# A change to a kernel

A Trainium2 kernel in raw Bass. Each change is traced through the code before it is run; then its result is given, and at the end why.

## The inputs

From the reference program:

~~~python
D_MODEL = 1024
BATCH = 1
SEQ = 128
DEPTH = 1
DEC_BATCH = 1
DEC_SEQ = 256
PAST_LEN = 128
GRID_W = 64
GLA_HEADS = 4
GLA_DK = 128
GLA_DV = 256
GLA_QK = GLA_HEADS * GLA_DK
GLA_VW = GLA_HEADS * GLA_DV
GLA_RANK = 16
GLA_TAU = 16.0
CHUNK = 64
DIFF_HEADS = 8
DIFF_DH = 64
DIFF_QK = DIFF_HEADS * 2 * DIFF_DH
DIFF_VW = DIFF_HEADS * 2 * DIFF_DH
Q_BLOCK = 128
ROPE_BASE = 10000.0
ROPE_AXIS_DIM = DIFF_DH // 2
N_EXPERTS = 16
EXPERT_FF = 2816
CAPACITY_FACTOR = 2
EPS = 1e-6
IN_SIZES = (GLA_QK, GLA_QK, GLA_VW, GLA_VW, GLA_RANK, GLA_RANK, DIFF_QK, DIFF_QK, DIFF_VW, D_MODEL, D_MODEL)
IN_WIDTH = 2 * GLA_QK + 2 * GLA_VW + 2 * GLA_RANK + 2 * DIFF_QK + DIFF_VW + 2 * D_MODEL
kernel_name = 'hybrid_gla_diffattn_ec_dit_step'
~~~

The reference program's inputs, by name, type and shape:

~~~text
x_prompt: float32 [1, 128, 1024]
x_sample: float32 [1, 256, 1024]
cache_diff_k: float32 [1, 1, 128, 8, 2, 64]
cache_diff_v: float32 [1, 1, 128, 8, 128]
state_gla_fwd: float32 [1, 1, 4, 128, 256]
state_gla_bwd: float32 [1, 1, 4, 128, 256]
c: float32 [1, 1024]
c_ctx: float32 [1024]
w_mod: float32 [1, 1024, 6144]
b_mod: float32 [1, 6144]
w_in: float32 [1, 1024, 8224]
w_alpha_f: float32 [1, 16, 512]
b_alpha_f: float32 [1, 512]
w_alpha_b: float32 [1, 16, 512]
b_alpha_b: float32 [1, 512]
gla_norm_g: float32 [1, 256]
w_proj_a: float32 [1, 1024, 1024]
lambda_q1: float32 [1, 64]
lambda_k1: float32 [1, 64]
lambda_q2: float32 [1, 64]
lambda_k2: float32 [1, 64]
subln_g: float32 [1, 128]
w_proj_b: float32 [1, 1024, 1024]
w_out: float32 [1, 1024, 1024]
ln1_g: float32 [1, 1024]
ln1_b: float32 [1, 1024]
w_router: float32 [1, 1024, 16]
w_exp_gate: float32 [1, 16, 1024, 2816]
w_exp_up: float32 [1, 16, 1024, 2816]
w_exp_down: float32 [1, 16, 2816, 1024]
ln2_g: float32 [1, 1024]
ln2_b: float32 [1, 1024]
~~~

## The kernel

This version passes the check below. Parts that the changes do not touch are left out, as marked.

~~~python
from collections import namedtuple
from contextlib import ExitStack
import numpy as np
import concourse.bass as bass
from concourse import mybir
ALU = mybir.AluOpType
ACT = mybir.ActivationFunctionType
AX = mybir.AxisListType
F32 = mybir.dt.float32
I32 = mybir.dt.int32
U32 = mybir.dt.uint32
F32R = mybir.dt.float32r
P = 128
D = 1024
KT = D // P
SEQ, DEC, PAST = 128, 256, 128
T = (SEQ + DEC) // P
NT = T * P
BANK = 512
GRID_W = 64
GH, DK, DV, RANK, CHUNK = 4, 128, 256, 16, 64
NCH = NT // CHUNK
GLA_TAU = 16.0
AH, DH = 8, 64
NKEY = NT + PAST
LAM_INIT = 0.8 - 0.6
ROPE_HALF = DH // 4
NE, FF = 16, 2816
CAP_C, CAP_L = 2 * SEQ // NE, 2 * DEC // NE
SLOT = 64
LAT0, CTX0, END0 = 0, CAP_L, CAP_L + CAP_C
# ... lines 32 to 37 left out
ORDER = (1, 2, 0)
# ... lines 39 to 45 left out
PAIR = [n % 2 for n in range(WO_FIRST)] + [2, 0]
# ... lines 47 to 58 left out
HALF_MAJOR = [(n, h) for h in range(2) for n in range(T)]
# ... lines 60 to 79 left out
J_PB = _out_jobs("pb", "pb", HALF_MAJOR)
# ... lines 81 to 89 left out
GLA_UPD = {0: [(0, 0), (0, 1), (1, 1), (1, 0)], 1: [(0, 2), (0, 3), (0, 4), (1, 5), (1, 4), (1, 3)]}
ATT_ITEMS = [(t, h) for t in range(T) for h in range(AH)]
F_HT, F_QT, F_KT, F_OA, F_OD = ((KT * f, KT) for f in range(5))
F_M, F_H2 = ((5 * KT + 2 * T * f, 2 * T) for f in range(2))
# ... lines 94 to 115 left out
QUARTER = 2 * FF
RING = 6 * QUARTER
FT = FF // (2 * P)
# ... lines 119 to 121 left out
FCH = [(0, 4), (4, 8), (8, 11)]
UNIT = T * D
WS0 = RING - WSLOTS * KT * BANK
def trunk_layer(nc, x_prompt, x_sample, cache_k, cache_v, st_f, st_b, c, c_ctx, w_mod, b_mod, w_in,
# ... lines 126 to 128 left out
    mods = nc.dram_tensor("mods", (2, 6, D), F32, kind="Internal").ap()
    with ExitStack() as ctx:
# ... lines 131 to 133 left out
        def sem(name):
            return ctx.enter_context(nc.semaphore(name))
# ... lines 136 to 149 left out
        X, H, O1, O2, O3, O4 = (sb(n, [P, UNIT]) for n in ("X", "H", "O1", "O2", "O3", "O4"))
# ... lines 151 to 154 left out
        banks = ctx.enter_context(nc.psum_tensor("banks", [P, 8, BANK], F32))
        ident = kf[:, 0:P]
# ... lines 157 to 159 left out
        def s(name, a=0, b=None):
            lo, hi = SM[name]
            return sm[:, lo + a:(lo + b if b is not None else hi)]
        def rows(t):
            return t.rearrange("p (t d) -> p t d", t=T)
        def reg(a, n):
            return ring[:, a:a + n]
# ... lines 167 to 185 left out
        x_r, xn = rows(X[:]), rows(O2[:])
# ... lines 187 to 210 left out
        SV = [B[:, i * 1536:(i + 1) * 1536].rearrange("p (u v) -> p u v", v=DV) for i in range(2)]
        eb = s("eb").rearrange("p (w c) -> p w c", w=2)
        o_a = rows(O1[:])
        qd, kd, vd = rows(O3[:]), rows(O4[:]), rows(O2[:])
        qT = cols(reg(0, UNIT))
        kT = reg(UNIT, AH * NKEY).rearrange("p (h n) -> p h n", n=NKEY)
        vc = reg(7168, D)
        kc = reg(8192, D)
        rope_tmps = [A[:, 1024 + i * 256:1280 + i * 256] for i in range(4)]
        pp = [[Dm[:, (i * 4 + q) * 384:(i * 4 + q + 1) * 384] for q in range(4)] for i in range(2)]
        o_d = rows(O3[:])
        ra, ga, gb = rows(E), rows(O4[:]), rows(reg(0, UNIT))
        merged = rows(reg(UNIT, UNIT))
# ... lines 224 to 234 stand in the diff
        r0 = 2 * D + KT * NE
        aff = O3[:, r0:r0 + T * NE].rearrange("p (t e) -> p t e", t=T)
        rst = O3[:, r0 + 48:r0 + 64]
        slots = O1[0:NE, D + 384:D + 512]
        gates = O1[0:NE, D + 512:D + 640]
        idxu = O1[0:NE, D + 640:D + 704].bitcast(U32)
        idxT, gateT = H[:, 704:720], H[:, 720:736]
        slot_bc = H[:, 1024:1024 + NE * SLOT].rearrange("p (e s) -> p e s", e=NE)
        g2s, l2g, l2b = (O1[:, i * D:(i + 1) * D] for i in range(3))
# ... lines 244 to 256 stand in the diff
            r = GLA_UPD[q][u][1] % 2
            n = sum(1 for w, ch in GLA_UPD[q][:u] if ch % 2 == r)
            b = 4 + r if n < 2 else 6 - 4 * r
            return banks[:, b, (n % 2) * DV:(n % 2 + 1) * DV]
# ... lines 261 to 297 left out
        job_done = sem("job_done")
        job_out = {"a": sem("job_copied_by_scalar"), "v": sem("job_copied_by_vector")}
        tb_done = sem("turned")
# ... lines 301 to 329 left out
        att_ocp = sem("att_outputs_copied")
        od_sq = sem("att_deviations")
        gates_on = sem("gates_on")
        oa_g = sem("gla_gated")
# ... lines 334 to 347 stand in the diff
        rt_aff = sem("router_probs")
        rt_tr = sem("router_probs_turned")
        rt_slots = sem("slots_ready")
        rt_lat = sem("latent_slots_ready")
# ... lines 352 to 355 left out
        rt_tt = sem("slots_turned")
        rt_cols = sem("slot_columns_ready")
        land_g = [sem(f"gate_quarter{i}_loaded") for i in range(4)]
        land_u = [sem(f"up_quarter{i}_loaded") for i in range(4)]
        land_d = [sem(f"down_group{i}_loaded") for i in range(4)]
        gate_used = sem("gate_quarters_used")
        up_used = sem("up_quarters_used")
# ... lines 363 to 370 stand in the diff
        hidt_cp = sem("hidden_turned_copied")
        y_cp = sem("expert_out_copied")
        comb_done = sem("combined")
        acc_done = sem("accumulated")
# ... lines 375 to 401 left out
        def wait_high_slot(eng, n):
            if n < 2:
                eng.wait_ge(mod0_used, 4 * n + 4)
            elif n == WO_FIRST:
                eng.wait_ge(job_done, J_PA[-1] + 1)
            else:
                eng.wait_ge(job_done, last_job_of(before_in_pair(n)[-1]) + 1)
        gate_v = [w_gate[0], w_up[0]]
        @block.sync
        def _(sp):
# ... lines 412 to 414 left out
            sp.dma_start(x_r[:, 0, :], x_prompt[0]).then_inc(ld_x[0], 16)
            sp.dma_start(x_r[:, 1:3, :], x_sample[0].rearrange("(t p) d -> p t d", p=P)).then_inc(ld_x[1], 16)
            for k in range(KT):
                sp.dma_start(wslot[k // 2].rearrange("p k n -> p (k n)")[:, k % 2 * 2 * D:(k % 2 + 1) * 2 * D],
                             w_mod[0, k * P:(k + 1) * P, 0:2 * D]).then_inc(ld_mod0[k], 16)
            sp.dma_start(wab, w_in[0].rearrange("(k p) n -> p k n", p=P)[:, :, C_AB:C_AB + 2 * RANK]).then_inc(ld_ab, 16)
            def load_chunk(n):
                if n < 2:
                    sp.wait_ge(mod0_used, 4 * n + 2)
                elif n == WO_FIRST:
                    sp.wait_ge(job_done, J_PA[-1] + 1)
                else:
                    sp.wait_ge(low_used, before_in_pair(n)[-1] + 1)
                dst = wslot[2 * PAIR[n]] if PAIR[n] < 2 else reg(4 * UNIT, KT * BANK).rearrange("p (k n) -> p k n", k=KT)
                sp.dma_start(dst, w_chunk(n)).then_inc(wsem[PAIR[n]], 16)
            def load_pieces(i0, i1):
                for i in range(i0, i1):
# ... lines 432 to 434 left out
                    sp.dma_start(piece[i % 2], w_mod[0, k * P:(k + 1) * P, 2 * D * (b + 1):2 * D * (b + 2)]).then_inc(ld_piece[i % 2], 16)
# ... lines 436 to 469 left out
            for q in range(2, 4):
                sp.wait_ge(gate_used, q - 1)
                load_quarter(1, q)
            for g in range(4):
                if g == 0:
                    sp.wait_ge(gate_used, 4)
                else:
                    sp.wait_ge(up_used, min(g, 2))
                down(0, g)
            with sp.Fori(1, NE) as e:
                for q, (used, n) in enumerate(((up_used, 1), (up_used, 0), (down_used, 3), (down_used, 2))):
                    sp.wait_ge(used, e * 4 - n)
                    sp.dma_start(quarter(q), gate_up(0, e, q)).then_inc(land_g[q], 16)
                for q, (used, n) in enumerate(((down_used, -1), (down_used, 0), (gate_used, 1), (gate_used, 2))):
                    sp.wait_ge(used, e * 4 + n)
                    sp.dma_start(quarter((4 + q) % 6), gate_up(1, e, q)).then_inc(land_u[q], 16)
                for g, (used, n) in enumerate(((gate_used, 4), (up_used, 1), (up_used, 2), (up_used, 2))):
                    sp.wait_ge(used, e * 4 + n)
                    down(e, g)
            for t in range(T):
                sp.wait_ge(f_ready, t + 1)
                dst = y_prompt[0] if t == 0 else y_sample[0, (t - 1) * P:t * P, :]
                sp.dma_start(dst, x_r[:, t, :]).then_inc(stored, 16)
# ... lines 493 to 496 left out
        def _(pool):
# ... lines 498 to 507 left out
            pool.dma_start(resetm, k_r[0:1].to_broadcast((P, NT))).then_inc(ld_small, 16)
# ... lines 509 to 511 left out
            for i, v in enumerate((lq1, lk1, lq2, lk2)):
                pool.dma_start(lamv[:, i * DH:(i + 1) * DH], v.to_broadcast((P, DH))).then_inc(ld_small, 16)
# ... lines 514 to 524 left out
            for h in range(GH):
                i = 2 * h
                pool.wait_ge(gla_s, 10 * h + 4)
                for w, dst in enumerate((new_f, new_b)):
                    pool.dma_start(dst[0, 0, h], SV[i % 2][:, 2 * w + 1, :]).then_inc(gla_st, 16)
# ... lines 530 to 538 left out
            pool.wait_ge(od_rs, 1)
            for t in range(T):
                v = o_d[:, t, :].rearrange("p (h v) -> p h v", h=AH)
                pool.tensor_tensor(v, v, s("eb", AH * t, AH * t + AH)[:, :, None].to_broadcast((P, AH, P)), ALU.mult).then_inc(od_g, 1)
# ... lines 543 to 567 stand in the diff
            pool.wait_ge(rt_all, 1)
            pool.dma_start(l2g, ln2_g.to_broadcast((P, D))).then_inc(ld_end, 16)
            pool.dma_start(l2b, ln2_b.to_broadcast((P, D))).then_inc(ld_end, 16)
        @block.tensor
        def _(pe):
            turned = [0]
            def batch(srcs):
                b = turned[0]
                if b >= 2:
                    pe.wait_ge(tb_out[b % 2], (b - 2) // 2 + 1)
                for i, src in enumerate(srcs):
                    x = pe.transpose(banks[:, 2 + b % 2, i * P:(i + 1) * P], src, ident)
                x.then_inc(tb_done, 1)
                turned[0] += 1
            def job(j, k0=0, k1=KT):
# ... lines 583 to 597 left out
                else:
                    a_hi, a_lo = {"pa": (oaT_high, oaT_low), "pb": (odT_high, odT_low),
                                  "wo": (mT_high, mT_low)}.get(kind, (hT_high, hT_low))
                    last = j == last_job_of(chunk)
# ... lines 602 to 623 left out
                if k1 == KT:
                    x.then_inc(job_done, 1)
# ... lines 626 to 642 left out
            pe.transpose(banks[:, 4, 0:16], crow_s, ident[0:16, 0:16]).then_inc(c_turned, 1)
# ... lines 644 to 698 left out
            def gla_out(i):
# ... lines 700 to 706 left out
                for a, t in enumerate(GLA_TILES[q]):
# ... lines 708 to 710 left out
                    pe.matmul(out, AS[i % 2][:, a, :], va[:, t, h * DV:(h + 1) * DV], start=True, stop=False,
                              skip_group_check=True)
# ... lines 713 to 800 left out
            def turn_half(src, n, b):
                t = ORDER[n]
                batch([src[:, t, k * P:(k + 1) * P] for k in range(4 * b, 4 * b + 4)])
            def turn_tile(src, n):
                for b in range(2):
                    turn_half(src, n, b)
            for n, j in enumerate(J_PB):
                job(j)
# ... lines 809 to 820 stand in the diff
                t = ORDER[n]
                pe.wait_ge(rt_aff, n + 1)
                pe.transpose(lat_probs[:, (t - 1) * P:t * P] if t else context_probs, aff[:, t, :], ident).then_inc(rt_tr, 1)
            wait_tile(pe, F_M, 0)
            job(J_WO[0])
            wait_job_copied(pe, J_PB[-1])
            turn_tile(merged, 2)
            job(J_WO[1])
            wait_tile(pe, F_M, 1)
            job(J_WO[2])
            job(J_WO[3])
# ... lines 832 to 873 stand in the diff
                                  start=True, stop=True)
                x.then_inc(rt_all, 1)
            def rows_so_far(ns):
                for n in ns:
# ... lines 878 to 914 stand in the diff
                wd = reg(DOWN0, FF // P * D).rearrange("p (i w d) -> p i w d", w=2, d=D)
# ... lines 916 to 921 stand in the diff
                            for w in range(2):
# ... lines 923 to 934 stand in the diff
            expert(NE - 1, last=True)
        def wait_turned(eng, b):
            eng.wait_ge(tb_done, b + 1)
        def family_copies(eng, f, copy, parity, beside=None):
            for k in range(parity, KT, 2):
                wait_turned(eng, f[0] + k)
                copy(k, banks[:, 2 + k % 2, :]).then_inc(tb_out[parity], 1)
                if beside:
                    beside(k)
        def tile_copy(eng, f, n, dst, copy, parity):
            t = ORDER[n]
            wait_turned(eng, f[0] + 2 * n + parity)
            copy(dst[:, 4 * parity:4 * parity + 4, t * P:(t + 1) * P],
                 banks[:, 2 + parity, :].rearrange("p (k n) -> p k n", n=P)).then_inc(tb_out[parity], 1)
        @block.scalar
        def _(act):
            steps = [0]
            def link(x):
                steps[0] += 1
                x.then_inc(a_chain, 1)
                act.wait_ge(a_chain, steps[0])
            def cp(out, in_, scale=1.0):
                return act.activation(out, in_, ACT.Copy, scale=scale)
            def job_copy(j):
                kind, chunk, i, half, who = JOBS[j]
                assert who == "a"
                act.wait_ge(job_done, j + 1)
# ... lines 962 to 964 left out
                else:
                    dst = {"va": va, "qd": qd, "kd": kd, "vd": vd, "ra": ra, "ga": ga, "gb": gb}[kind]
# ... lines 967 to 973 left out
            def split_high(n, k0=0, k1=KT):
# ... lines 975 to 977 left out
                for k in range(k0, k1):
                    cp(w_high_of(n, k), w_raw(n, k)).then_inc(w_high, 1)
# ... lines 980 to 1008 left out
            cp(modrow[0], banks[:, 6, :]).then_inc(mod_copied, 1)
# ... lines 1010 to 1074 left out
            for i in range(n + 2):
                if i < n:
                    exps(i)
                if 1 <= i <= n:
                    nk = 1 if ATT_ITEMS[i - 1][0] == 0 else 3
                    act.wait_ge(att_t, i)
                    cp(pp[(i - 1) % 2][3][:, 0:nk * P], banks[:, 6, 0:nk * P]).then_inc(att_tcp, 1)
# ... lines 1082 to 1090 left out
            act.activation(s("eb", 24, 48), s("eb", 0, 24), ACT.Sqrt, scale=1.0 / (2 * DH), bias=s("eps")).then_inc(od_sq, 1)
# ... lines 1092 to 1104 left out
            act.activation(O4[:], O4[:], ACT.Sigmoid).then_inc(gates_on, 1)
# ... lines 1106 to 1109 left out
            def merged_high(n):
                t = ORDER[n]
                for parity in range(2):
                    wait_turned(act, F_M[0] + 2 * n + parity)
                    cp(mT_high[:, 4 * parity:4 * parity + 4, t * P:(t + 1) * P],
                       banks[:, 2 + parity, :].rearrange("p (k n) -> p k n", n=P)).then_inc(mt_high, 1)
            for n in range(T):
                merged_high(n)
            def router_exps(n):
                t = ORDER[n]
                act.wait_ge(rt_max, n + 1)
                act.activation(aff[:, t, :], banks[:, 4 + t, 0:NE], ACT.Exp, bias=rst[:, 3 + t:4 + t],
                               accum_out=rst[:, 6 + t:7 + t]).then_inc(rt_exp, 1)
            def times_alpha(n):
                t = ORDER[n]
                act.activation(x_r[:, t, :], x_r[:, t, :], ACT.Copy, scale=ALPHA).then_inc(acc_done, 2)
            def x1_dev(n, m):
# ... lines 1127 to 1157 stand in the diff
            def expert(e):
                act.wait_ge(gate_used, e * 4 + 4)
                for b, (i0, i1) in enumerate(FCH):
                    act.activation(hid[:, i0 * P:i1 * P], banks[:, b, 0:(i1 - i0) * P], ACT.Silu).then_inc(silu_done, 1)
                for b, (i0, i1) in enumerate(FCH):
                    act.wait_ge(hidt_done, e * 3 + b + 1)
# ... lines 1164 to 1173 stand in the diff
        @block.vector
        def _(dve):
            steps = [0]
            def note(x):
                steps[0] += 1
                return x.then_inc(v_chain, 1)
            def settle():
                dve.wait_ge(v_chain, steps[0])
            def link(x):
                note(x)
                settle()
            def half_stats(t, w, src=x_r):
                bn = s("bn").rearrange("p (t w n) -> p t w n", t=T, n=6)
                note(dve.bn_stats(bn[:, t, w, :], src[:, t, w * BANK:(w + 1) * BANK]))
            def stats(t, src=x_r, ws=(0, 1)):
# ... lines 1189 to 1193 left out
            def rstd(t):
                link(dve.reciprocal(s("rstd", t, t + 1), s("std", t, t + 1)))
            def affine(dst, t, g, b, src=x_r, cs=slice(0, D)):
                link(dve.scalar_tensor_tensor(out=dst[:, t, cs], in0=src[:, t, cs], scalar=s("mv", 2 * t, 2 * t + 1), in1=g[:, cs],
                                              op0=ALU.subtract, op1=ALU.mult))
                return dve.scalar_tensor_tensor(out=dst[:, t, cs], in0=dst[:, t, cs], scalar=s("rstd", t, t + 1), in1=b[:, cs],
                                                op0=ALU.mult, op1=ALU.add)
            def job_copy(j):
                kind, chunk, i, half, who = JOBS[j]
                assert who == "v"
                dve.wait_ge(job_done, j + 1)
                b = banks[:, j % 2, :]
                cs = slice(half * BANK, (half + 1) * BANK)
# ... lines 1207 to 1224 left out
                else:
                    if kind == "ga":
                        dve.wait_ge(kv_stored, 32)
                    dst = {"vd": vd, "ra": ra, "ga": ga}[kind]
# ... lines 1229 to 1242 left out
            for t in range(T):
                dve.tensor_scalar(xn[:, t, :], x_r[:, t, :], s("mv", 2 * t, 2 * t + 1), s("rstd", t, t + 1),
                                  ALU.subtract, ALU.mult).then_inc(xn_ready, 1)
# ... lines 1246 to 1309 left out
            full = (P, GH * NCH, CHUNK)
# ... lines 1311 to 1334 left out
            def rope(key, half):
                src, jobs = {"q": (qd, J_QD), "k": (kd, J_KD)}[key]
                for t in (1, 2):
# ... lines 1338 to 1340 left out
                    cs = ropec[:, t - 1][:, None].to_broadcast((P, AH, 2, ROPE_HALF))
# ... lines 1342 to 1351 left out
            for i, (h, q) in enumerate(GLA_ITEMS):
# ... lines 1353 to 1369 left out
                for u, (w, ch) in enumerate(GLA_UPD[q]):
                    up = gla_up(q, u)
                    dst = SV[i % 2][:, u, :]
                    first = u % len([x for x in GLA_UPD[q] if x[0] == w]) == 0
# ... lines 1374 to 1392 left out
            def neg_max(i):
# ... lines 1394 to 1400 left out
                dve.tensor_scalar(s("nb", m, m + 2), s("mx", m, m + 2), -DH ** -0.5, None, ALU.mult).then_inc(att_nb, 1)
            def difference(i):
# ... lines 1403 to 1412 left out
                dve.scalar_tensor_tensor(out=pd, in0=p0, scalar=s("rs", m, m + 1), in1=p1, op0=ALU.mult,
                                         op1=ALU.add).then_inc(att_pd, 1)
# ... lines 1415 to 1428 left out
            for t in range(T):
                dve.tensor_tensor(o_a[:, t, :], o_a[:, t, :], ra[:, t, :], ALU.mult).then_inc(oa_g, 1)
            family_copies(dve, F_OA, lambda k, b: dve.tensor_scalar(oaT[:, k, :], b[:, 0:NT], s("gla_g", k % 2, k % 2 + 1), None, ALU.mult), 1,
                          lambda k: split(15, k - 1, k + 1))
            def split_columns(kind, k):
# ... lines 1434 to 1438 left out
                dve.tensor_tensor(low[:, k:k + 2, :], src[:, k:k + 2, :], high[:, k:k + 2, :].bitcast(F32),
                                  ALU.subtract).then_inc(o_split[kind], 1)
# ... lines 1441 to 1444 left out
            for n, j in enumerate(J_PA):
# ... lines 1446 to 1454 left out
            def merged_low(n):
                t = ORDER[n]
                for parity in range(2):
                    dve.wait_ge(mt_high, 2 * n + parity + 1)
                    ks = slice(4 * parity, 4 * parity + 4)
                    dve.tensor_tensor(mT_low[:, ks, t, :], banks[:, 2 + parity, :].rearrange("p (k n) -> p k n", n=P),
                                      mT_high[:, ks, t * P:(t + 1) * P].bitcast(F32), ALU.subtract).then_inc(tb_out[parity], 1)
# ... lines 1462 to 1470 stand in the diff
                    split(20)
                else:
                    merged_low(n - T - 1)
                    split(21, KT // 2 * (n - T - 1), KT // 2 * (n - T))
            dve.wait_ge(ld_x2, 32)
            def softmax_max(n):
                t = ORDER[n]
                dve.wait_ge(rt_log, n + 1)
                dve.tensor_reduce(rst[:, 3 + t:4 + t], banks[:, 4 + t, 0:NE], AX.X, ALU.max, negate=True).then_inc(rt_max, 1)
            def softmax_scale(n):
                t = ORDER[n]
                dve.wait_ge(rt_exp, n + 1)
                link(dve.reciprocal(rst[:, 9 + t:10 + t], rst[:, 6 + t:7 + t]))
                dve.tensor_scalar(aff[:, t, :], aff[:, t, :], rst[:, 9 + t:10 + t], None, ALU.mult).then_inc(rt_aff, 1)
            def layer_norms(n, between):
                t = ORDER[n]
                stats(t).then_inc(x1_var[0], 1)
                dve.wait_ge(x1_std[0], n + 1)
                rstd(t)
                link(affine(x_r, t, l1g, l1b))
# ... lines 1491 to 1493 left out
                rstd(t)
                dve.tensor_scalar(s("nmr", t, t + 1), s("mv", 2 * t, 2 * t + 1), s("rstd", t, t + 1), -1.0,
                                  ALU.mult, ALU.mult).then_inc(x1_ready, 1)
            def best(probs, s0, r, rounds):
                v = gates[:, s0 + 8 * r:s0 + 8 * r + 8]
                link(dve.max(v, probs))
                note(dve.max_index(idxu[:, s0 + 8 * r:s0 + 8 * r + 8], v, probs))
                settle()
                if r < rounds - 1:
                    link(dve.match_replace(probs, v, probs, -1.0))
# ... lines 1504 to 1510 stand in the diff
            note(dve.memset(slots, -1.0))
            note(dve.memset(gates, 0.0))
            t = ORDER[2]
# ... lines 1514 to 1536 stand in the diff
            best(lat_probs, LAT0, 1, CAP_L // 8)
            softmax_scale(2)
            best(lat_probs, LAT0, 2, CAP_L // 8)
            best(lat_probs, LAT0, 3, CAP_L // 8)
            dve.tensor_scalar(slots[:, LAT0:LAT0 + CAP_L], idxu[:, LAT0:LAT0 + CAP_L], float(SEQ), None, ALU.add).then_inc(rt_lat, 1)
            dve.wait_ge(rt_tr, 3)
            best(context_probs, CTX0, 0, CAP_C // 8)
            def first_selection(t):
                s0 = LAT0 if t else CTX0
                dve.tensor_scalar(sel[:, t, :], banks[:, 1, s0:s0 + CAP_L], iota_c[:, t:t + 1], None, ALU.is_equal).then_inc(sel_ready, 1)
# ... lines 1547 to 1549 left out
            best(context_probs, CTX0, 1, CAP_C // 8)
            dve.tensor_copy(slots[:, CTX0:CTX0 + CAP_C], idxu[:, CTX0:CTX0 + CAP_C]).then_inc(rt_ctx, 1)
            dve.wait_ge(rt_first, 2)
            first_selection(0)
            dve.wait_ge(rt_lat, 1)
# ... lines 1555 to 1565 stand in the diff
            def at(e):
# ... lines 1567 to 1574 stand in the diff
                    dve.wait_ge(rt_bc, 2)
                    for t in (1, 2, 0):
# ... lines 1577 to 1599 stand in the diff
            expert(NE - 1, last=True)
            sums = banks[:, 0:2 * T, :].rearrange("p (t w) n -> p t (w n)", t=T)
            dve.wait_ge(ld_end, 32)
            def final(t):
                dve.wait_ge(f_std, t + 1)
                rstd(t)
                affine(x_r, t, l2g, l2b, sums).then_inc(f_ready, 1)
            for t in range(T):
                dve.wait_ge(comb_done, 6 * (NE - 1) + 2 * t + 2)
# ... lines 1609 to 1633 left out
~~~

## The check

Each version is built for the chip and then run in the instruction-level simulator with its race detector on. The run must end, and the outputs must be finite and agree with the reference within bounds. A version can fail by a data race, a semaphore race, a deadlock, NaN or inf, wrong values, a read of memory that it has not written, or a refusal by the build. The simulator fills memory that was never written with NaN and refuses most reads of bytes that still belong to an earlier tile.

## Change 1, to the kernel above

~~~diff
--- before.py
+++ after.py
@@ -224,11 +224,13 @@
         oaT, odT = cols(E), cols(O2[:])
         mT_high, mT_low = cols(H_r[:]), O4_r[:].rearrange("p (t k n) -> p k t n", t=T, n=P)
         g1b = O1[:, 0:2 * D].rearrange("p (g d) -> p g d", g=2)
-        l1g, l1b = O1[:, 2 * D:3 * D], O2[:, 0:D]
-        sh2b = O2[:, D:3 * D].rearrange("p (g d) -> p g d", g=2)
-        sc2b = O3[:, 0:2 * D].rearrange("p (g d) -> p g d", g=2)
+        l1g, l1b = O1[:, 2 * D:3 * D], O3[:, 0:D]
+        wrg = O3[:, D:D + 2 * KT * NE].rearrange("p (g k e) -> p g k e", g=2, k=KT)
         wr = O3[:, 2 * D:2 * D + KT * NE].rearrange("p (k e) -> p k e", k=KT)
         iota_r = O3[:, 2560:2560 + NT]
+        sc2k, sc2n, sh2k, sh2n = (O3[:, 2944 + 16 * i:2960 + 16 * i].rearrange("p (g k) -> p g k", g=2) for i in range(4))
+        sc2x, sh2x = (O3[:, 3008 + 16 * i:3024 + 16 * i].rearrange("p (i w g) -> p i w g", i=4, w=2) for i in range(2))
+        sc2x_m, sh2x_m = (x.rearrange("p i w g -> p (i w) g") for x in (sc2x, sh2x))
         h2 = rows(O4[:])
         lat_probs, context_probs = banks[0:NE, 7, 0:DEC], banks[0:NE, 5, 0:SEQ]
         h2T = cols(H[:])
@@ -244,13 +246,13 @@
         hid = O2[:, 0:HALF]
         hidT = O2[:, HALF:2 * HALF].rearrange("p (i n) -> p i n", n=P)
         sel = O2[:, 2 * HALF:2 * HALF + T * CAP_L].rearrange("p (t s) -> p t s", t=T)
-        hid_cols = hid.rearrange("p (n i) -> p i n", i=FT)
-        h2_cols = O4[:].rearrange("p (t k n) -> p t k n", t=T, k=KT)
+        hid_cols = hid.rearrange("p (i n) -> p i n", i=FT)
         def h2_half(t, w):
-            return h2_cols[:, t, 4 * w:4 * w + 4, :]
-        def in_columns(row, w):
-            return row.rearrange("p (n k) -> p k n", k=KT)[:, 4 * w:4 * w + 4, :]
-        xeT = O3[:, BANK:2 * BANK].rearrange("p (k s) -> p k s", k=KT)
+            return h2[:, t, :].rearrange("p (n w k) -> p n w k", w=2, k=4)[:, :, w, :]
+        xe = O3[:, 0:BANK]
+        xe_cols = xe.rearrange("p (n k) -> p k n", k=4)
+        xeT = O3[:, BANK:2 * BANK].rearrange("p (m s) -> p m s", m=KT)
+        xeT_g = O3[:, BANK:2 * BANK].rearrange("p (m g s) -> p m g s", m=KT, g=2)
         yrow = O3[:, 2 * BANK:4 * BANK]
         selT = O3[:, 4 * BANK:4 * BANK + NT]
         def gla_up(q, u):
@@ -334,14 +336,13 @@
         od_rs = sem("att_norms")
         od_g = sem("att_normalised")
         bc_loaded = sem("broadcast_rows_loaded")
-        bc_late = sem("last_broadcast_rows_loaded")
         x1_var = [sem("x1_variances"), sem("h2_variances")]
         x1_std = [sem("x1_deviations"), sem("h2_deviations")]
         x1_ready = sem("x1_and_its_norms")
         h2_norm = sem("h2_normalised_by_scalar")
-        h2_scaled = sem("h2_halves_scaled")
+        h2_first = sem("last_h2_first_half")
         x_scaled = sem("x_scaled")
-        h2_ready = [sem(f"h2_tile{n}_ready") for n in range(T)]
+        mod2_cols = sem("second_mod_columns_ready")
         rt_log = sem("router_logits")
         rt_max = sem("router_neg_max")
         rt_exp = sem("router_exps")
@@ -363,8 +364,12 @@
         down_used = sem("down_groups_used")
         sel_ready = sem("selection_ready")
         selT_ready = sem("combination_ready")
-        xet_done = sem("expert_columns_done")
-        xet_cp = sem("expert_columns_copied")
+        xe_done = sem("expert_rows_gathered")
+        xe_cp = sem("expert_rows_copied")
+        xet_done = sem("expert_columns_turned")
+        xet_scaled = sem("expert_columns_scaled")
+        xet_cp = sem("expert_columns_ready")
+        up_block = sem("up_blocks_done")
         silu_done = sem("gate_silu")
         hid_done = sem("hidden_ready")
         hidt_done = sem("hidden_turned")
@@ -543,25 +548,16 @@
             pool.wait_ge(mod_stored, 16 * 8)
             pool.wait_ge(kv_stored, 32)
             pool.wait_ge(tb_done, F_OD[0] + F_OD[1])
+            pool.dma_start(l1g, ln1_g.to_broadcast((P, D))).then_inc(bc_loaded, 16)
+            pool.dma_start(l1b, ln1_b.to_broadcast((P, D))).then_inc(bc_loaded, 16)
             for g in range(2):
                 pool.dma_start(g1b[:, g, :], mods[g, 2:3].to_broadcast((P, D))).then_inc(bc_loaded, 16)
-                pool.dma_start(sc2b[:, g, :], mods[g, 4:5].to_broadcast((P, D))).then_inc(bc_loaded, 16)
-            pool.dma_start(l1g, ln1_g.to_broadcast((P, D))).then_inc(bc_loaded, 16)
-            pool.dma_start(wr, w_router[0].rearrange("(p k) e -> p k e", p=P)).then_inc(bc_loaded, 16)
+            pool.dma_start(wr, w_router[0].rearrange("(k p) e -> p k e", p=P)).then_inc(bc_loaded, 16)
             pool.dma_start(iota_r, k_r[1:2].to_broadcast((P, NT))).then_inc(bc_loaded, 16)
-            pool.wait_ge(job_done, J_PB[-1] + 1)
-            for g in range(2):
-                pool.dma_start(sh2b[:, g, :], mods[g, 3:4].to_broadcast((P, D))).then_inc(bc_late, 16)
-            pool.dma_start(l1b, ln1_b.to_broadcast((P, D))).then_inc(bc_late, 16)
-            for n in range(2):
-                t = ORDER[n]
-                g = min(t, 1)
-                pool.wait_ge(h2_norm, n + 1)
-                for w in range(2):
-                    dst = h2_half(t, w)
-                    pool.tensor_tensor(dst, dst, in_columns(sc2b[:, g, :], w), ALU.mult).then_inc(h2_scaled, 1)
-                    pool.wait_ge(h2_scaled, 2 * n + w + 1)
-                    pool.tensor_tensor(dst, dst, in_columns(sh2b[:, g, :], w), ALU.add).then_inc(h2_ready[n], 1)
+            for q, near, far in ((4, sc2k, sc2n), (3, sh2k, sh2n)):
+                pool.dma_start(near, mods[:, q].rearrange("g (p k) -> p g k", k=KT)).then_inc(bc_loaded, 16)
+                for g in range(2):
+                    pool.dma_start(far[:, g, :], mods[g, q].rearrange("(k p) -> p k", p=P)).then_inc(bc_loaded, 16)
             wait_job_copied(pool, J_WO[-1])
             for p0, g in ((0, 1), (CAP_L, 0), (SLOT, 1), (SLOT + CAP_L, 0)):
                 pool.dma_start(g2s[p0:p0 + 32], mods[g, 5:6].to_broadcast((32, D))).then_inc(ld_g2, 16)
@@ -809,12 +805,17 @@
                 if n > T:
                     wait_job_copied(pe, J_PB[n - 1])
                     turn_tile(merged, n - T - 1)
+            def shift_logits(n):
+                t = ORDER[n]
+                for k in range(KT):
+                    pe.matmul(banks[:, 4 + t, 0:NE], sh2n[:, min(t, 1), k:k + 1].to_broadcast((P, P)), wr[:, k, :],
+                              start=(k == 0), stop=False)
             def logits(n, b):
                 t = ORDER[n]
                 pe.wait_ge(tb_out[b], F_H2[0] // 2 + n + 1)
                 for k in range(4 * b, 4 * b + 4):
-                    x = pe.matmul(banks[:, 4 + t, 0:NE], h2T[:, k, t * P:(t + 1) * P], wr[:, k, :],
-                                  start=(k == 0), stop=(k == KT - 1))
+                    x = pe.matmul(banks[:, 4 + t, 0:NE], h2T[:, k, t * P:(t + 1) * P], wrg[:, min(t, 1), k, :],
+                                  start=False, stop=(k == KT - 1))
                 if b:
                     x.then_inc(rt_log, 1)
             def turn_probs(n):
@@ -832,42 +833,50 @@
             wait_tile(pe, F_M, 2)
             job(J_WO[4])
             job(J_WO[5])
-            pe.wait_ge(h2_ready[0], 2)
-            turn_tile(h2, 0)
+            pe.wait_ge(mod2_cols, 2)
+            for n in range(T):
+                shift_logits(n)
+            for n in range(2):
+                pe.wait_ge(h2_norm, n + 1)
+                turn_tile(h2, n)
+                for b in range(2):
+                    logits(n, b)
+            turn_probs(0)
+            pe.wait_ge(h2_first, 1)
+            turn_half(h2, 2, 0)
+            pe.wait_ge(h2_norm, 3)
+            turn_half(h2, 2, 1)
+            turn_probs(1)
             for b in range(2):
-                logits(0, b)
-            for n in (1, 2):
-                for b in range(2):
-                    pe.wait_ge(h2_ready[n], b + 1)
-                    turn_half(h2, n, b)
-                    if n == 2 and b:
-                        turn_probs(0)
-                    logits(n, b)
-            turn_probs(1)
+                logits(2, b)
             turn_probs(2)
             wait_job_copied(pe, J_WO[-1])
             def one_expert(e):
                 return ident[0:NE, e:e + 1].to_broadcast((NE, P))
-            def gather(k, ts):
-                s0 = k % 4 * SLOT + (LAT0 if ts[0] else CTX0)
+            def gather(ts):
                 for t in ts:
-                    x = pe.matmul(banks[:, 6 + k // 4, s0:s0 + CAP_L], h2_cols[:, t, k, :], sel[:, t, :],
-                                  start=(t == ts[0]), stop=(t == ts[-1]))
+                    s0 = LAT0 if t else CTX0
+                    for w in range(2):
+                        x = pe.matmul(banks[64 * w + s0:64 * w + s0 + CAP_L, 3, :], sel[:, t, :], h2_half(t, w),
+                                      start=(t < 2), stop=(t != 1))
                 return x
+            def turn_expert(n):
+                pe.wait_ge(xe_cp, n)
+                for i in range(4):
+                    x = pe.transpose(banks[:, 4, i * P:(i + 1) * P], xe_cols[:, i, :], ident)
+                x.then_inc(xet_done, 1)
             pe.wait_ge(rt_lat, 1)
             pe.matmul(banks[:, 1, 0:CAP_L], one_expert(0), slots[:, 0:CAP_L], start=True, stop=True).then_inc(rt_first, 1)
             pe.wait_ge(sel_ready, 2)
-            for k in range(KT):
-                gather(k, (1, 2))
+            gather((1, 2))
             pe.wait_ge(rt_ctx, 1)
             pe.matmul(banks[:, 1, CAP_L:SLOT], one_expert(0), slots[:, CAP_L:SLOT], start=True, stop=True).then_inc(rt_first, 1)
             pe.wait_ge(sel_ready, 3)
-            for k in range(KT):
-                x = gather(k, (0,))
-            x.then_inc(xet_done, 1)
+            gather((0,)).then_inc(xe_done, 1)
+            turn_expert(1)
             pe.wait_ge(rt_slots, 2)
-            pe.transpose(banks[:, 3, 0:NE], slots, ident[0:NE, 0:NE])
-            pe.transpose(banks[:, 3, NE:2 * NE], gates, ident[0:NE, 0:NE]).then_inc(rt_tt, 1)
+            pe.transpose(banks[:, 5, 0:NE], slots, ident[0:NE, 0:NE])
+            pe.transpose(banks[:, 5, NE:2 * NE], gates, ident[0:NE, 0:NE]).then_inc(rt_tt, 1)
             def broadcast_slots():
                 for e in range(NE):
                     x = pe.matmul(banks[:, 6 + e // 8, e % 8 * SLOT:(e % 8 + 1) * SLOT], one_expert(e), slots[:, 0:SLOT],
@@ -878,37 +887,62 @@
                     t, dc = divmod(n, 2)
                     pe.matmul(banks[:, n, :], ident, x_r[:, t, dc * BANK:(dc + 1) * BANK],
                               start=True, stop=False, skip_group_check=True)
+            def combine(e, ns):
+                for n in ns:
+                    t, dc = divmod(n, 2)
+                    if n >= 3:
+                        pe.wait_ge(acc_done, e * 6 + (6 + n - 2))
+                    pe.matmul(banks[:, 3 + n % 3, :], selT[:, t * P:(t + 1) * P], yrow[:, dc * BANK:(dc + 1) * BANK],
+                              start=True, stop=True).then_inc(comb_done, 1)
+            def block_products(m, q, kk, b):
+                w4 = reg(((4 * m + q) % 6) * QUARTER, QUARTER).rearrange("p (k n i w) -> p k w i n", k=2, i=FT, w=2)
+                k = 2 * q + kk
+                i0, i1 = FCH[b]
+                for w in range(2):
+                    x = pe.matmul(banks[64 * w:64 * w + 64, 3 * m + b, 0:(i1 - i0) * P].rearrange("p (i n) -> p i n", n=P),
+                                  xeT[:, 2 * (k % 4) + k // 4, :], w4[:, kk, w, i0:i1, :], start=(k == 0), stop=(k == KT - 1))
+                return x
             def expert(e, first=False, last=False):
-                if not first:
-                    pe.wait_ge(sel_ready, e * T + T)
-                    for k in range(KT):
-                        gather(k, (1, 2))
-                        x = gather(k, (0,))
-                    x.then_inc(xet_done, 1)
-                pe.wait_ge(xet_cp, 2 * e + 2)
+                pe.wait_ge(xet_cp, e + 1)
+                for q in range(4):
+                    pe.wait_ge(land_g[q], e * 16 + 16)
+                    for kk in range(2):
+                        for b in range(len(FCH)):
+                            x = block_products(0, q, kk, b)
+                    x.then_inc(gate_used, 1)
+                    if first:
+                        if q == 1:
+                            broadcast_slots()
+                    elif q == 0:
+                        pe.wait_ge(selT_ready, e)
+                        pe.wait_ge(y_cp, e * 2)
+                        combine(e - 1, range(3))
+                    elif q == 1:
+                        combine(e - 1, range(3, 6))
+                if first:
+                    pe.wait_ge(rt_cols, 2)
                 pe.wait_ge(acc_done, e * 6 + 6)
-                for m, (land, used) in enumerate(((land_g, gate_used), (land_u, up_used))):
-                    for q in range(4):
-                        pe.wait_ge(land[q], e * 16 + 16)
-                        w4 = reg(((4 * m + q) % 6) * QUARTER, QUARTER).rearrange("p (k m w) -> p k w m", k=2, w=2)
-                        for kk in range(2):
-                            k = 2 * q + kk
-                            for b, (i0, i1) in enumerate(FCH):
-                                for w in range(2):
-                                    x = pe.matmul(banks[64 * w:64 * w + 64, 3 * m + b, 0:(i1 - i0) * P],
-                                                  xeT[:, k, :],
-                                                  w4[:, kk, w, i0 * P:i1 * P], start=(k == 0), stop=(k == KT - 1))
-                        x.then_inc(used, 1)
-                    if first and m == 0:
-                        broadcast_slots()
-                        pe.wait_ge(rt_cols, 2)
-                pe.wait_ge(hid_done, e * 3 + 3)
+                for q in range(3):
+                    pe.wait_ge(land_u[q], e * 16 + 16)
+                    for kk in range(2):
+                        for b in range(len(FCH)):
+                            x = block_products(1, q, kk, b)
+                    x.then_inc(up_used, 1)
+                pe.wait_ge(land_u[3], e * 16 + 16)
+                for b in range(len(FCH)):
+                    for kk in range(2):
+                        x = block_products(1, 3, kk, b)
+                    x.then_inc(up_used if b == 2 else up_block, 1)
                 for b, (i0, i1) in enumerate(FCH):
+                    pe.wait_ge(hid_done, e * 3 + b + 1)
                     for i in range(i0, i1):
                         x = pe.transpose(banks[:, b, (i - i0) * P:(i - i0 + 1) * P], hid_cols[:, i, :], ident)
                     x.then_inc(hidt_done, 1)
                 if last:
                     rows_so_far(range(3, 6))
+                else:
+                    pe.wait_ge(sel_ready, e * T + 2 * T)
+                    gather((1, 0, 2)).then_inc(xe_done, 1)
                 pe.wait_ge(hidt_cp, e * 3 + 3)
                 if first:
                     pe.wait_ge(rt_bc, 2)
@@ -916,6 +950,8 @@
                 for g, (i0, i1) in enumerate(DOWN_GROUPS):
                     if last and g == 1:
                         rows_so_far(range(3))
+                    if g == 1 and not last:
+                        turn_expert(e + 2)
                     pe.wait_ge(land_d[g], e * 16 + 16)
                     for i in range(i0, i1):
                         for dc in range(2):
@@ -923,12 +959,13 @@
                                 x = pe.matmul(banks[64 * w:64 * w + 64, 6 + dc, :], hidT[:, i, 64 * w:64 * w + 64],
                                               wd[:, i, w, dc * BANK:(dc + 1) * BANK], start=(i == 0), stop=(i == FT - 1))
                     x.then_inc(down_used, 1)
-                pe.wait_ge(selT_ready, e + 1)
-                pe.wait_ge(y_cp, e * 2 + 2)
-                for t in range(T):
-                    for dc in range(2):
-                        pe.matmul(banks[:, 2 * t + dc, :], selT[:, t * P:(t + 1) * P], yrow[:, dc * BANK:(dc + 1) * BANK],
-                                  start=not last, stop=True, skip_group_check=last).then_inc(comb_done, 1)
+                if last:
+                    pe.wait_ge(selT_ready, e + 1)
+                    pe.wait_ge(y_cp, e * 2 + 2)
+                    for t in range(T):
+                        for dc in range(2):
+                            pe.matmul(banks[:, 2 * t + dc, :], selT[:, t * P:(t + 1) * P], yrow[:, dc * BANK:(dc + 1) * BANK],
+                                      start=False, stop=True, skip_group_check=True).then_inc(comb_done, 1)
             expert(0, first=True)
             with pe.Fori(1, NE - 1) as e:
                 expert(e)
@@ -1127,31 +1164,36 @@
                 t = ORDER[n]
                 act.wait_ge(x1_var[m], n + 1)
                 act.activation(s("std", t, t + 1), s("mv", 2 * t + 1, 2 * t + 2), ACT.Sqrt, bias=s("eps")).then_inc(x1_std[m], 1)
-            for n in range(2):
+            def normalised(n, cs=slice(0, D)):
                 t = ORDER[n]
-                x1_dev(n, 0)
-                x1_dev(n, 1)
                 act.wait_ge(x1_ready, n + 1)
-                act.activation(h2_cols[:, t], x_r[:, t, :].rearrange("p (n k) -> p k n", k=KT), ACT.Identity, scale=s("rstd", t, t + 1),
+                act.activation(h2[:, t, cs], x_r[:, t, cs], ACT.Identity, scale=s("rstd", t, t + 1),
                                bias=s("nmr", t, t + 1)).then_inc(h2_norm, 1)
+            x1_dev(0, 0)
+            x1_dev(0, 1)
+            normalised(0)
+            x1_dev(1, 0)
             for parity in range(2):
                 tile_copy(act, F_H2, 0, h2T, cp, parity)
+            x1_dev(1, 1)
+            normalised(1)
+            tile_copy(act, F_H2, 1, h2T, cp, 0)
             x1_dev(2, 0)
-            for parity in range(2):
-                tile_copy(act, F_H2, 1, h2T, cp, parity)
+            tile_copy(act, F_H2, 1, h2T, cp, 1)
             x1_dev(2, 1)
+            normalised(2, slice(BANK, D))
             router_exps(0)
-            for parity in range(2):
-                tile_copy(act, F_H2, 2, h2T, cp, parity)
             router_exps(1)
+            tile_copy(act, F_H2, 2, h2T, cp, 1)
             router_exps(2)
-            act.wait_ge(h2_norm, 2)
-            times_alpha(0)
-            times_alpha(1)
-            act.wait_ge(h2_ready[2], 2)
-            times_alpha(2)
-            act.wait_ge(xet_done, 1)
-            cp(xeT[:, 0:4, :], banks[:, 6, 0:4 * SLOT].rearrange("p (k s) -> p k s", s=SLOT)).then_inc(xet_cp, 1)
+            act.wait_ge(h2_norm, 3)
+            act.wait_ge(h2_first, 1)
+            for n in range(T):
+                times_alpha(n)
+            def rows_copied(n):
+                act.wait_ge(xe_done, n)
+                cp(xe, banks[:, 3, :]).then_inc(xe_cp, 1)
+            rows_copied(1)
             act.wait_ge(rt_all, 1)
             for w in range(2):
                 cp(slot_bc[:, 8 * w:8 * w + 8, :], banks[:, 6 + w, :].rearrange("p (e s) -> p e s", s=SLOT)).then_inc(rt_bc, 1)
@@ -1164,10 +1206,11 @@
                     act.activation(hidT[:, i0:i1, :], banks[:, b, 0:(i1 - i0) * P].rearrange("p (i n) -> p i n", n=P),
                                    ACT.Copy).then_inc(hidt_cp, 1)
             expert(0)
-            with act.Fori(1, NE) as e:
-                act.wait_ge(xet_done, e + 1)
-                act.activation(xeT[:, 0:4, :], banks[:, 6, 0:4 * SLOT].rearrange("p (k s) -> p k s", s=SLOT), ACT.Copy).then_inc(xet_cp, 1)
+            rows_copied(2)
+            with act.Fori(1, NE - 1) as e:
                 expert(e)
+                rows_copied(e + 2)
+            expert(NE - 1)
             for t in range(T):
                 act.wait_ge(f_var, t + 1)
                 act.activation(s("std", t, t + 1), s("mv", 2 * t + 1, 2 * t + 2), ACT.Sqrt, bias=s("eps")).then_inc(f_std, 1)
@@ -1462,9 +1505,14 @@
             for n, j in enumerate(J_PB):
                 job_copy(j)
                 if n == 0:
-                    dve.wait_ge(bc_loaded, 112)
+                    dve.wait_ge(bc_loaded, 192)
                     for g in range(2):
-                        note(dve.tensor_scalar(sc2b[:, g, :], sc2b[:, g, :], 1.0, None, ALU.add))
+                        note(dve.tensor_scalar(sc2n[:, g, :], sc2n[:, g, :], 1.0, None, ALU.add))
+                        dve.tensor_scalar(sc2x[:, :, :, 1 - g], sc2k[:, g, :].rearrange("p (w i) -> p i w", w=2), 1.0, None, ALU.add)
+                        dve.tensor_copy(sh2x[:, :, :, 1 - g], sh2k[:, g, :].rearrange("p (w i) -> p i w", w=2))
+                    settle()
+                    for g in range(2):
+                        dve.tensor_tensor(wrg[:, g], wr, sc2n[:, g, :, None].to_broadcast((P, KT, NE)), ALU.mult).then_inc(mod2_cols, 1)
                 elif n < T:
                     split(19, KT // 2 * (n - 1), KT // 2 * n)
                 elif n == T:
@@ -1504,7 +1552,6 @@
             job_copy(J_WO[0])
             merged_low(2)
             job_copy(J_WO[1])
-            dve.wait_ge(bc_late, 48)
             layer_norms(0, J_WO[2])
             job_copy(J_WO[3])
             layer_norms(1, J_WO[4])
@@ -1514,23 +1561,21 @@
             half_stats(t, 0)
             job_copy(J_WO[5])
             stats(t, ws=(1,)).then_inc(x1_var[0], 1)
+            softmax_max(0)
             dve.wait_ge(x1_std[0], 3)
             rstd(t)
             link(affine(x_r, t, l1g, l1b))
             stats(t).then_inc(x1_var[1], 1)
-            softmax_max(0)
+            softmax_max(1)
             dve.wait_ge(x1_std[1], 3)
             rstd(t)
-            g = min(t, 1)
-            for w in range(2):
-                dst = h2_half(t, w)
-                link(dve.scalar_tensor_tensor(out=dst, in0=in_columns(x_r[:, t, :], w), scalar=s("mv", 2 * t, 2 * t + 1),
-                                              in1=in_columns(sc2b[:, g, :], w), op0=ALU.subtract, op1=ALU.mult))
-                dve.scalar_tensor_tensor(out=dst, in0=dst, scalar=s("rstd", t, t + 1), in1=in_columns(sh2b[:, g, :], w),
-                                         op0=ALU.mult, op1=ALU.add).then_inc(h2_ready[2], 1)
+            dve.tensor_scalar(s("nmr", t, t + 1), s("mv", 2 * t, 2 * t + 1), s("rstd", t, t + 1), -1.0,
+                              ALU.mult, ALU.mult).then_inc(x1_ready, 1)
+            dve.tensor_scalar(h2[:, t, 0:BANK], x_r[:, t, 0:BANK], s("mv", 2 * t, 2 * t + 1), s("rstd", t, t + 1),
+                              ALU.subtract, ALU.mult).then_inc(h2_first, 1)
             softmax_scale(0)
-            softmax_max(1)
             softmax_scale(1)
+            tile_copy(dve, F_H2, 2, h2T, dve.tensor_copy, 0)
             dve.wait_ge(rt_tr, 2)
             best(lat_probs, LAT0, 0, CAP_L // 8)
             softmax_max(2)
@@ -1555,11 +1600,17 @@
             dve.wait_ge(rt_ctx, 1)
             dve.tensor_copy(slots[:, SLOT:2 * SLOT], slots[:, 0:SLOT]).then_inc(rt_slots, 1)
             dve.tensor_copy(gates[:, SLOT:2 * SLOT], gates[:, 0:SLOT]).then_inc(rt_slots, 1)
-            dve.wait_ge(xet_done, 1)
-            dve.tensor_copy(xeT[:, 4:8, :], banks[:, 7, 0:4 * SLOT].rearrange("p (k s) -> p k s", s=SLOT)).then_inc(xet_cp, 1)
+            def expert_columns(n):
+                dve.wait_ge(xet_done, n)
+                turned = banks[:, 4, :].rearrange("p (m g s) -> p m g s", m=KT, g=2)
+                full = (P, KT, 2, CAP_L)
+                dve.tensor_tensor(xeT_g, turned, sc2x_m[:, :, :, None].to_broadcast(full), ALU.mult).then_inc(xet_scaled, 1)
+                dve.wait_ge(xet_scaled, n)
+                dve.tensor_tensor(xeT_g, xeT_g, sh2x_m[:, :, :, None].to_broadcast(full), ALU.add).then_inc(xet_cp, 1)
+            expert_columns(1)
             dve.wait_ge(rt_tt, 1)
-            dve.tensor_copy(idxT, banks[:, 3, 0:NE]).then_inc(rt_cols, 1)
-            dve.tensor_copy(gateT, banks[:, 3, NE:2 * NE]).then_inc(rt_cols, 1)
+            dve.tensor_copy(idxT, banks[:, 5, 0:NE]).then_inc(rt_cols, 1)
+            dve.tensor_copy(gateT, banks[:, 5, NE:2 * NE]).then_inc(rt_cols, 1)
             dve.wait_ge(rt_cols, 2)
             dve.wait_ge(ld_g2, 64)
             dve.wait_ge(acc_done, 6)
@@ -1567,8 +1618,11 @@
                 return slice(e, e + 1) if isinstance(e, int) else bass.ds(e, 1)
             def expert(e, first=False, last=False):
                 if not first:
-                    dve.wait_ge(xet_done, e + 1)
-                    dve.tensor_copy(xeT[:, 4:8, :], banks[:, 7, 0:4 * SLOT].rearrange("p (k s) -> p k s", s=SLOT)).then_inc(xet_cp, 1)
+                    for n in range(2 * T):
+                        t, dc = divmod(n, 2)
+                        dve.wait_ge(comb_done, e * 6 + n - 5)
+                        dst = x_r[:, t, dc * BANK:(dc + 1) * BANK]
+                        dve.tensor_tensor(dst, dst, banks[:, 3 + n % 3, :], ALU.add).then_inc(acc_done, 1)
                 dve.tensor_scalar(selT, iota_r, idxT[:, at(e)], gateT[:, at(e)],
                                   ALU.is_equal, ALU.mult).then_inc(selT_ready, 1)
                 if not last:
@@ -1577,23 +1631,20 @@
                         s0 = LAT0 if t else CTX0
                         dve.tensor_scalar(sel[:, t, :], slot_bc[:, at(e + 1), s0:s0 + CAP_L].rearrange("p e s -> p (e s)"),
                                           iota_c[:, t:t + 1], None, ALU.is_equal).then_inc(sel_ready, 1)
-                dve.wait_ge(up_used, e * 4 + 4)
                 for b, (i0, i1) in enumerate(FCH):
+                    if b < 2:
+                        dve.wait_ge(up_block, e * 2 + b + 1)
+                    else:
+                        dve.wait_ge(up_used, e * 4 + 4)
                     dve.wait_ge(silu_done, e * 3 + b + 1)
                     dve.tensor_tensor(hid[:, i0 * P:i1 * P], hid[:, i0 * P:i1 * P], banks[:, 3 + b, 0:(i1 - i0) * P],
                                       ALU.mult).then_inc(hid_done, 1)
+                if not last:
+                    expert_columns(e + 2)
                 dve.wait_ge(down_used, e * 4 + 4)
                 for dc in range(2):
                     cs = slice(dc * BANK, (dc + 1) * BANK)
                     dve.tensor_tensor(yrow[:, cs], banks[:, 6 + dc, :], g2s[:, cs], ALU.mult).then_inc(y_cp, 1)
-                if last:
-                    return
-                for t in range(T):
-                    for dc in range(2):
-                        n = 2 * t + dc
-                        dve.wait_ge(comb_done, e * 6 + n + 1)
-                        dst = x_r[:, t, dc * BANK:(dc + 1) * BANK]
-                        dve.tensor_tensor(dst, dst, banks[:, n, :], ALU.add).then_inc(acc_done, 1)
             expert(0, first=True)
             with dve.Fori(1, NE - 1) as e:
                 expert(e)
~~~

### Trace

1. Hunks in order.
- Views: `l1b` moves to O3[0:1024]; `wrg` is O3[1024:1280]; sc2k/sc2n/sh2k/sh2n and `sc2x`/`sh2x` fill O3[2944:3040].
- `hid` becomes (i n); `xe` is O3[0:512]; `xeT` is indexed by m.
- Semaphores: `bc_late`, `h2_scaled`, `h2_ready` go; `h2_first`, `mod2_cols`, `xe_done`, `xe_cp`, `xet_scaled`, `up_block` arrive.
- Pool: twelve DMAs on `bc_loaded`, no h2 arithmetic.
- PE: `shift_logits`, logits against `wrg`, row gather in bank 3, turn in bank 4, slot turns in bank 5, combine deferred into the next expert on banks 3 to 5.
- Scalar: half-tile normalise, `rows_copied`. Vector: `wrg`, `expert_columns`, adds moved to the start of an expert.

2. Space in O3 (3072 columns). `wr` is 2048..2176, `aff` 2176..2224, `rst` 2224..2240, `iota_r` 2560..2944, the new columns 2944..3040. None overlap. Later `xe`, `xeT` cover `l1b`, `yrow` covers `wrg`, `selT` (2048..2432) covers `wr`, `aff`, `rst`. `xe` is written after `xe_done`, which follows `rt_lat`, issued by Vector after its last `affine`. The others follow logits and `rt_tr` 3. The earlier `l1b` load lands after `pool.wait_ge(tb_done, F_OD[0] + F_OD[1])`, when `o_d` has been turned.

3. Count of `bc_loaded`: l1g, l1b, two g1b, wr, iota_r make 6; each of two q gives 1 + 2, so 6 more. 12 × 16 = 192, the full total Vector awaits, so no partial count can satisfy it. `sh2n` and `wr` reach PE through `mod2_cols` 2. `sc2n` is settled before the `wrg` multiply.

4. Is the algebra the same? Router: x̂(1+sc)+sh times wr equals x̂·wrg plus sh·wr. `wr`, `sc2n`, `sh2n` and the h2 turn all use (k p). `shift_logits` has a (P,128) broadcast stationary column, giving every token the same sum. It starts banks 4, 5 and 6 with `start=(k == 0)`; `logits` then adds with start=False. No later start touches these banks until the probabilities are out: the turns use 2 and 3, context_probs goes to bank 5 only after `rt_aff` 3.

5. Gather layout. Element d = 8n+4w+k goes to row 64w+s, column 4n+k. `xe_cols[:, i, :]` turned gives partition n, column 128i+64w+s, so m = 2i+w. `block_products` reads `2 * (k % 4) + k // 4`; with k = 4w+i this is 2i+w. `sc2x[:, :, :, 1 - g]` puts mods row 1 (latents) at slot group 0 and row 0 (context) at group 1, matching slots 0..31 and 32..63.

6. Start flags in bank 3. Row groups start at 0, 64 for latents and 32, 96 for context, 32 rows each: one quadrant each. For (1, 0, 2): t=1 starts quadrants 0 and 2, t=0 starts 1 and 3, t=2 adds to 0 and 2. The Trainium skill (PSUM) states that the clear covers the bank in the quadrants written only, so t=0 leaves the open latent sums alone. Every start partition is a legal column tile.

7. Is the gather operand accepted? `h2_half` is (P,128,4) with steps 8 and 1, while the output is a flat 512 columns. Element counts agree and the order is the wanted one. `block_products` reshapes its output to match, this call does not. Whether the builder compares shapes or only sizes is not in the printed lines, and the Trainium skill does not say. This remains an open risk.

8. Hidden order. `w4` splits m as n·11+i, 2·128·11·2 = 5632 = QUARTER. Outputs and `hid` are (i n), and the turn of block i puts n on partitions, as the old (n i) did. `wd` is unchanged and still fits.

9. h2 chain, possible deadlock. Scalar: x1_dev(1,0) before copying tile n=0 needs `x1_var[0]` 2, from layer_norms(1). PE has issued all six WO jobs first. Vector's `softmax_max(0)` needs `rt_log` 1: norm 0, turn, copies, all without later Vector work. `softmax_max(1)` needs both n=1 copies; x1_dev(2,0) between them waits for `x1_var[0]` 3, posted earlier. PE's `turn_probs(0)` needs router_exps(0), which needs `x1_ready` 3, issued before softmax_scale(0). Batch 50 is released by `h2_first`, 51 by `h2_norm` 3; Vector copies 50 and Scalar 51. No cycle.

10. Overwrites there: h2 shares O4 with `mT_low`. Tile t=0 is written after job_copy(J_WO[5]). `times_alpha` waits for `h2_norm` 3 and `h2_first` 1, covering both readers of x_r.

11. First expert. Bank 3 was batch 51's; `logits(2, 1)` waited for its copy. Bank 4's logits were read before `rt_aff` 3. Bank 5's context probabilities are finished before `rt_slots`. PE turns `xe` after `xe_cp` 1, Vector posts `xet_cp` 1, then copies bank 5. Up products on 3..5 follow `xet_cp` 1 and `rt_cols` 2.

12. Middle expert, e=1. PE waits for `xet_cp` 2: bank 4 read. After q=0, `selT_ready` 1 and `y_cp` 2 release combine(0). Bank 3's `xe` read ended at `xe_cp` 2. n=3, 4, 5 wait for `acc_done` 7, 8, 9, exactly the adds that emptied those banks. Vector waits for `comb_done` 1..6. `acc_done` 12 gates the up products. `selT` is rewritten only after `comb_done` 6, `yrow` later still.

13. Tail of that expert. `up_block` gains 2 per expert, waits are 2e+1 and 2e+2. `hid_done` b+1 releases each turn and follows Silu of that bank. After all three, bank 3 is free for the gather; `sel_ready` stands at 3+3(e+1) = 3e+6, the awaited value. Scalar's rows_copied(e+2) comes after the hidden copies, PE's `turn_expert(e + 2)` at down group 1, Vector's `expert_columns(e + 2)` before its `down_used` wait. Could `xeT` be overwritten while read? `xet_done` follows all products of e on the in-order PE. Could `sel` be? Its previous gather was confirmed by `xet_done` one expert earlier.

14. Last trips. Gathers: 1 + 15 = 16; Scalar's loop ends with rows_copied(16), Vector with expert_columns(16). Expert 15 runs combine(14), making `comb_done` 90, then `rows_so_far` seeds banks after `acc_done` 96. Final waits are 92, 94, 96, met by six last products.

15. Operand legality: `expert_columns` has three free dimensions, one PSUM input, and waits for `xet_scaled` n before the in-place add. The strided `(k p) -> p k` load has element runs; whether a permission is needed stands in omitted lines.

16. Weighing: no count, bank or layout disagrees. Riskiest new access is bank 4's reuse by turn, combine and up products, closed by the `hid_done` waits, `pe.wait_ge(xet_cp, e + 1)` and the `acc_done` waits. The remaining doubt is builder acceptance of the gather's shapes and the strided loads. Forecast: it should pass.

Verdict before the run: it passes the check (chance of passing: 82 in 100).

### Result

The version passed the check. It also gave the right result on a Trainium2 chip.

## Why change 1 passed

A near version failed with a data race:

~~~text
RaceCondition: Single-core race (core 0)
READ(O2) without proper synchronization with prior op WRITE(O2) which is Activation instruction #420, but this READ is only synchronized with Activation instructions through #419.
Prior Instruction I-6067 : ACT Activation out=[dt.float32@O2_set+512:[[3072, 128], [1, 512]]] in=[dt.float32@banks_set+512:[[4096, 128], [1, 512]], 0, 1, 0] func=ActivationFunctionType.Silu  update:S[gate_silu]++1
[cut]
~~~

From that version to this one:

~~~diff
--- before.py
+++ after.py
@@ -247,5 +247,5 @@
         hidT = O2[:, HALF:2 * HALF].rearrange("p (i n) -> p i n", n=P)
         sel = O2[:, 2 * HALF:2 * HALF + T * CAP_L].rearrange("p (t s) -> p t s", t=T)
-        hid_cols = hid.rearrange("p (n i) -> p i n", i=FT)
+        hid_cols = hid.rearrange("p (i n) -> p i n", i=FT)
         def h2_half(t, w):
             return h2[:, t, :].rearrange("p (n w k) -> p n w k", w=2, k=4)[:, :, w, :]
@@ -896,10 +896,10 @@
                               start=True, stop=True).then_inc(comb_done, 1)
             def block_products(m, q, kk, b):
-                w4 = reg(((4 * m + q) % 6) * QUARTER, QUARTER).rearrange("p (k m w) -> p k w m", k=2, w=2)
+                w4 = reg(((4 * m + q) % 6) * QUARTER, QUARTER).rearrange("p (k n i w) -> p k w i n", k=2, i=FT, w=2)
                 k = 2 * q + kk
                 i0, i1 = FCH[b]
                 for w in range(2):
-                    x = pe.matmul(banks[64 * w:64 * w + 64, 3 * m + b, 0:(i1 - i0) * P], xeT[:, 2 * (k % 4) + k // 4, :],
-                                  w4[:, kk, w, i0 * P:i1 * P], start=(k == 0), stop=(k == KT - 1))
+                    x = pe.matmul(banks[64 * w:64 * w + 64, 3 * m + b, 0:(i1 - i0) * P].rearrange("p (i n) -> p i n", n=P),
+                                  xeT[:, 2 * (k % 4) + k // 4, :], w4[:, kk, w, i0:i1, :], start=(k == 0), stop=(k == KT - 1))
                 return x
             def expert(e, first=False, last=False):
@@ -1610,6 +1610,6 @@
             expert_columns(1)
             dve.wait_ge(rt_tt, 1)
-            dve.tensor_copy(idxT, banks[:, 3, 0:NE]).then_inc(rt_cols, 1)
-            dve.tensor_copy(gateT, banks[:, 3, NE:2 * NE]).then_inc(rt_cols, 1)
+            dve.tensor_copy(idxT, banks[:, 5, 0:NE]).then_inc(rt_cols, 1)
+            dve.tensor_copy(gateT, banks[:, 5, NE:2 * NE]).then_inc(rt_cols, 1)
             dve.wait_ge(rt_cols, 2)
             dve.wait_ge(ld_g2, 64)
~~~

The place most easily broken is the hidden turn. Before the change PE waited for `hid_done, e * 3 + 3` before any transpose; now it waits for `e * 3 + b + 1` per block. That is sound only if block b reads nothing of a later block. `hid.rearrange("p (i n) -> p i n", i=FT)` ensures it: i in 0..4 is columns 0..512, exactly the first Silu and multiply.

With `"p (n i) -> p i n"`, each transpose steps by 11 through all 1408 columns. After `hid_done` 1 PE is ordered, through Vector's multiply, only behind the first Silu. The message shows this: the unsynchronised write is the Silu to `O2_set+512`, 512 wide, from `banks_set+512`, so block 1, activation #420, with synchronisation only through #419. The reader is not named. The printed code leaves the PE transpose of block 0: Vector's multiply reads only its own block and waits for that block's Silu. In the passing kernel before the change the wait for all three multiplies protected the strided read.

The second hunk belongs with it: `w4` as `(k n i w)` with `w4[:, kk, w, i0:i1, :]` stores products in (i n) order, so the turned data stay the same. The third hunk is a separate repair that the message does not report: PE turns the slots and gates into bank 5, and the near version's Vector copied them from bank 3. The deciding rule, that a read must be ordered after every write it overlaps, comes from the message and the code.

The trace in hindsight. The deciding facts lie apart: step 8 gives `hid` as (i n), step 13 says "`hid_done` b+1 releases each turn and follows Silu of that bank". Neither joins them by stating that the finer wait needs block b to read no column of a later block, and step 16 ranks bank 4 as riskiest instead. So the real risk was closed only in part. Step 7's doubt about the gather's shapes and step 15's about the strided loads were open guesses, the latter on omitted lines; the build's acceptance settles both. The counts 192, 3e+6, 90 and 96 recompute correctly.

To carry over. When one wait for all blocks is split into a wait per block, check that each block's read, strides included, touches only columns that its own wait covers, and that the writer's column order was changed with the reader's.
